# A change to a kernel

A Trainium2 kernel in raw Bass. Each change is traced through the code before it is run; then its result is given, and at the end why.

## The inputs

From the reference program:

~~~python
D_MODEL = 1024
BATCH = 1
SEQ = 512
DEPTH = 1
D_MIX = D_MODEL
D_RET = D_MIX // 2
D_POOL = D_MIX - D_RET
RET_HEADS = 8
RET_HEAD_DIM = D_RET // RET_HEADS
RET_CHUNK = 128
ROPE_BASE = 10000.0
POOL_WINDOWS = (2, 4, 8, 16)
POOL_GROUPS = len(POOL_WINDOWS)
POOL_GROUP_DIM = D_POOL // POOL_GROUPS
D_IN_PROJ = 4 * D_RET + D_POOL
N_EXPERTS = 32
TOP_K = 4
D_EXPERT = D_MODEL
SWIGLU_LIMIT = 7.0
SWIGLU_ALPHA = 1.702
PLE_DIM = 256
NORM_EPS = 1e-5
GN_EPS = 1e-5
CHUNK = 64
ROPE_THETA = 10000.0
RMS_EPS = 1e-6
NEG_INF = -1e30
A_HEADS = 8
A_HEAD_DIM = 64
A_WIDTH = A_HEADS * A_HEAD_DIM
IDX_HEADS = 8
IDX_DIM = 64
IDX_ROPE_DIM = 32
TOPK_MAX = 256
SPARSE_Q_BLOCK = 32
B_HEADS = 8
B_NOPE_DIM = 64
B_ROPE_DIM = 32
B_QK_DIM = B_NOPE_DIM + B_ROPE_DIM
B_V_DIM = 64
B_WIDTH = B_HEADS * B_V_DIM
Q_LORA = 384
KV_LORA = 256
DENSE_Q_BLOCK = 128
D_MIX_2 = A_WIDTH + B_WIDTH
_drawn_inputs = setup_inputs
def setup_inputs(seed=0):
    out = dict(first_inputs(seed))
    for name, value in second_inputs(seed + 1).items():
        if name != "x":
            out[name + "_2"] = value
    return out
def setup_inputs(seed=0):
    import zlib
    import numpy as np
    out = dict(_drawn_inputs(seed))
    spreads = {}
    factors = {'expert_b_gate_up': 5.548,
     'expert_b_down': 6.203,
     'norm_ple_w': 8.0,
     'norm_gain_2': 6.672,
     'a_q_norm_2': 8.0,
     'a_k_norm_2': 8.0,
     'b_q_latent_norm_2': 8.0,
     'b_kv_latent_norm_2': 8.0,
     'b_q_norm_2': 8.0,
     'b_k_norm_2': 8.0}
    for name, (base, spread) in spreads.items():
        noise = np.random.default_rng([zlib.crc32(name.encode()), seed]).standard_normal(out[name].shape)
        drawn = base * np.exp(spread * noise) if base else spread * noise
        out[name] = __import__('jax').numpy.asarray(drawn.astype(out[name].dtype))
    for name, factor in factors.items():
        out[name] = (out[name] * factor).astype(out[name].dtype)
    return out
~~~

## The kernel

This version passes the check below. Parts that the changes do not touch are left out, as marked.

~~~python
from contextlib import ExitStack
import numpy as np
import concourse.bass as bass
from concourse import mybir
F32 = mybir.dt.float32
F32R = mybir.dt.float32r
BF16 = mybir.dt.bfloat16
I32 = mybir.dt.int32
U32 = mybir.dt.uint32
ALU = mybir.AluOpType
ACT = mybir.ActivationFunctionType
X = mybir.AxisListType.X
ds = bass.ds
P = 128
S, D = 512, 1024
NT = S // P
KD = D // P
HEADS, DH = 8, 64
D_RET = HEADS * DH
WINDOWS = (2, 4, 8, 16)
PAD = max(WINDOWS)
E, TOPK = 32, 4
LIMIT, ALPHA = 7.0, 1.702
PLE = 256
NITEM = 48
EPS1, EPS2 = 1e-5, 1e-6
NEG = -1e30
TAKEN = -3e38
KEEP = 128
Q_LORA, KV_LORA = 384, 256
DQ_B = 96
HALF_A, HALF_I = DH // 2, 16
C_QA, C_KA, C_VA, C_GA, C_QI = 0, 512, 1024, 1536, 2048
C_KI, C_WI, C_CQ, C_CKV, C_KR, C_GB = 2560, 2624, 2632, 3016, 3272, 3304
# ... lines 35 to 37 left out
INDEX_TURN = (2, 2)
INDEX_SCORES = ((2, 3), (3, 0), (3, 0), (3, 1), (3, 2), (3, 3))
T_IX, T_QA, T_KA, T_LAT, T_B = 0, 5, 9, 13, 18
TWO_PI = 2 * np.pi
PI_A = 6.28125
PI_B = float(np.float32(np.floor((TWO_PI - PI_A) * 2 ** 21) / 2 ** 21))
PI_C = float(np.float32(TWO_PI - PI_A - PI_B))
ROUND = 12582912.0
class Cols:
    def __init__(self, **widths):
        self.at, self.n = {}, 0
        for name, w in widths.items():
            self.at[name] = (self.n, self.n + w)
            self.n += w
CONST = Cols(ident=P, causal=S, ustrict=P, ones=P, chunkbias=S, cos_a=NT * HALF_A, sin_a=NT * HALF_A,
             cos_i=NT * HALF_I, sin_i=NT * HALF_I, gq=NT * HEADS, gk=NT * HEADS, invw=4 * PAD,
             invfreq=HALF_A, iota32=E, iota48=NITEM, pmod=1, tok=NT)
SMALL = Cols(g_mix=KD, gn_w=4, pool_scale=4, g_ple=KD, gain2=KD, bq_lat=3, bkv_lat=2, router_b=E,
# ... lines 56 to 83 left out
def build_program(nc, d):
    ctx = ExitStack()
    with ctx:
        def sb(name, shape, dt=F32):
            return ctx.enter_context(nc.sbuf_tensor("sb_" + name, shape, dt))
        def sem(name):
            return ctx.enter_context(nc.semaphore(name))
        def dram(name, shape, dt=F32):
            return nc.dram_tensor("scratch_" + name, shape, dt, kind="Internal").ap()
# ... lines 93 to 95 left out
        wbuf = sb("wbuf", [P, 2, KD * 512])
# ... lines 97 to 101 left out
        xrows = sb("xrows", [P, NT * D])
# ... lines 103 to 110 left out
        bank = [ctx.enter_context(nc.psum_tensor(f"bank{i}", [P, 512], F32)) for i in range(8)]
        C = {k: cst[:, a:b] for k, (a, b) in CONST.at.items()}
        M = {k: sml[:, a:b] for k, (a, b) in SMALL.at.items()}
# ... lines 114 to 117 left out
        def stat(n, dt=F32):
            a = taken[0]
            taken[0] += n
            assert taken[0] <= 512
            v = st[:, a:a + n]
            return v if dt == F32 else v.bitcast(dt)
# ... lines 124 to 155 left out
        sin1 = scr[:, 128:256].rearrange("p (t f) -> p t f", t=NT)
        ang = scr[:, 256:384]
        turns = scr[:, 384:512]
        ctmp = scr[:, 512:640]
        yzero = scr[:, 1024:1024 + D]
        onehot = scr[:, 0:512].rearrange("p (a e) -> p a e", e=E)
        prod = scr[:, 512:1024].rearrange("p (a e) -> p a e", e=E)
        cmp48 = scr[:, 1024:1024 + NITEM * E].rearrange("p (i e) -> p i e", e=E)
        route = scr[:, 2560:3072]
        logits = route[:, 0:128].rearrange("p (t e) -> p t e", e=E)
        member = route[:, 128:256].rearrange("p (t e) -> p t e", e=E)
        gdense = route[:, 256:384].rearrange("p (t e) -> p t e", e=E)
        nblk, incl, base = route[:, 384:416], route[:, 416:448], route[:, 448:480]
        more = route[:, 480:512]
        gT = xrows[0:E, 0:S]
        bdown = wbuf[0:E, 0, 3072:4096]
        braw = wbuf[0:E, 0, 0:2048]
        bparts = grow[0:96, :].bitcast(BF16)
        bpart2 = wbuf[0:E, 1, 0:1024].bitcast(BF16)
        bpart3 = wbuf[0:E, 1, 1024:2048].bitcast(BF16)
        gu_w = [ring[:, c * 2048:(c + 1) * 2048] for c in range(8)]
        dn_w = [ring[:, 16384 + c * 2048:16384 + (c + 1) * 2048].rearrange("p (j n) -> p j n", j=2) for c in range(4)]
        xg, gate_s, up_s, sig_s = (xrows[:, i * 1024:(i + 1) * 1024] for i in range(4))
        y_s = scr[:, 2048:3072]
        def part(name, n, at, words):
            return nc.alloc_sbuf_tensor_at("sb_" + name, [P, n], F32R, offset=at + 4 * words)
        x_hi = part("x_hi", KD * S, xcols_at, 0)[:, :].rearrange("p (k s) -> p k s", k=KD)
        x_lo = part("x_lo", NT * D, xrows_at, 0)[:, :].rearrange("p (t n) -> p t n", t=NT)
        dense_hi = [[part(f"dense_hi{b}{i}", 1024, ring_at, at + i * 1024) for i in range(2)]
                    for b, at in enumerate((12288, NT * D_IN2))]
        dense_lo = [[part(f"dense_lo{b}{i}", 1024, ring_at, at + 2048 + i * 1024) for i in range(2)]
                    for b, at in enumerate((12288, NT * D_IN2))]
        w_hi = [part("w_hi0", 2048, wbuf_at, 0), part("w_hi1", 2048, wbuf_at, 2048), part("w_hi2", 2048, xcols_at, 2048)]
        w_lo = [part("w_lo0", 2048, wbuf_at, 4096), part("w_lo1", 2048, wbuf_at, 6144), part("w_lo2", 2048, h_at, 0)]
        xgT_hi, xgT_lo = part("xgT_hi", 1024, xcols_at, 0), part("xgT_lo", 1024, xcols_at, 1024)
        actT_hi, actT_lo = part("actT_hi", 1024, scr_at, 0), part("actT_lo", 1024, scr_at, 1024)
# ... lines 192 to 210 left out
        krow = xcols[:, 5 * S + 768:5 * S + 1536]
        kbT = xrows[:, :].rearrange("p (a s) -> p a s", a=HEADS)
        sS = [scr[:, i * 512:(i + 1) * 512] for i in range(3)]
        index_acc = [scr[:, 0:512], scr[:, 512:1024], ring[:, o2 + 8704:o2 + 9216]]
# ... lines 215 to 218 left out
        def out_gate(g):
            c = (C_GA, C_GB)[g // 4]
            return pr2[:, g % 4, c:c + 512]
        def qbT(hd):
            return pr2[:, hd, C_KA:C_KA + S] if hd < 4 else qiT[:, hd - 4, :]
# ... lines 224 to 226 left out
        h_dram = dram("h", [S, D])
# ... lines 228 to 244 left out
        h_half_st = sem("h_half_st")
# ... lines 246 to 266 left out
        rows_st = sem("rows_st")
# ... lines 268 to 273 left out
        gT_done = sem("gT_done")
        gT_ev = sem("gT_ev")
        bd_ld = sem("bd_ld")
        bd_done = sem("bd_done")
        bd_ev = sem("bd_ev")
        braw_ld = sem("braw_ld")
        bsplit = sem("bsplit")
        bp_ld = sem("bp_ld")
# ... lines 282 to 287 left out
        w_hi_rdy = sem("w_hi_rdy")
        w_lo_rdy = sem("w_lo_rdy")
        w_used = sem("w_used")
# ... lines 291 to 345 left out
        norm_T = sem("norm_T")
# ... lines 347 to 350 left out
        gu_ld = [sem(f"gu_ld{i}") for i in range(8)]
        dn_ld = [sem(f"dn_ld{i}") for i in range(4)]
        plain_cols = [sem(f"plain_cols{i}") for i in range(2)]
        x_ld = [sem(f"x_ld{i}") for i in range(NT)]
        SQ = {"mix": 0, "moe": 1, "ple": 2, "fin": 3, "two": 4}
        NORM = {"mix": 0, "moe": 1, "ple": 2, "two": 3}
        B_MIX, B_POOL, B_RET, B_PLE, B_TWO, B_OUT = 0, 8, 12, 16, 24, 32
        block = ctx.enter_context(nc.Block())
        def in_cols(ap, n, w=512):
            return ap[:, n * 512:n * 512 + w].rearrange("(k p) n -> p k n", p=P)
        IN_ORDER = (0, 1, 4, 2, 3)
        chunks = [(in_cols(d["w_in"], n), 8, 512) for n in IN_ORDER]
        chunks += [(in_cols(d["w_out"], n), 8, 512) for n in range(2)]
        L_PLE = len(chunks)
# ... lines 365 to 369 left out
        L_UQ = len(chunks)
# ... lines 371 to 374 left out
        def dense_no(L):
            return L if L < L_UQ else L - 2
        def step_used(m):
            return 7 * (m // 4) + (m % 4 + 1 if m % 4 < 3 else 7)
        def result_done(q, t):
            return 7 * q + 4 + t
        def step_chunk(m):
            q = m // 4
            L = q if q < L_UQ else q + 2
            return L, int(L >= L_IN2), chunks[L][2]
        def chunk_used(L):
            if L in (L_UQ, L_UQ + 1):
                return (qb_done if L == L_UQ else kv_done), NT
            return dense_lo_rdy, 4 * (dense_no(L) + 1)
        def wview(L):
            _, k, w = chunks[L]
            return wbuf[:, L % 2, 0:k * w].rearrange("p (k n) -> p k n", k=k)
        @block.sync
        def _(sp):
            def load_chunk(L):
                if L >= 2:
                    used, n = chunk_used(L - 2)
                    sp.wait_ge(used, n)
                sp.dma_start(wview(L), chunks[L][0]).then_inc(w_ld[L % 2], 16)
            sp.wait_ge(x_ld[NT - 1], 16)
            for L in range(L_PLE):
                load_chunk(L)
            sp.wait_ge(dense_lo_rdy, 4 * L_PLE)
            sp.dma_start(braw, d["expert_b_gate_up"]).then_inc(braw_ld, 16)
            sp.dma_start(bdown, d["expert_b_down"]).then_inc(bd_ld, 16)
            def load_gu(e, c):
                sp.dma_start(gu_w[c], d["expert_w_gate_up"][ds(e, 1), c * P:(c + 1) * P, :].rearrange("o p n -> p (o n)")
                             ).then_inc(gu_ld[c], 16)
            def load_dn(e, c):
                sp.dma_start(dn_w[c], d["expert_w_down"][ds(e, 1), c * 256:(c + 1) * 256, :]
                             .rearrange("o (j p) n -> p (o j) n", p=P)).then_inc(dn_ld[c], 16)
            sp.wait_ge(wo_ev, 8)
            for c in range(8):
                load_gu(0, c)
            for c in range(4):
                load_dn(0, c)
            sp.wait_ge(item_rdy, 1)
            last = sp.value_load(last_item[0:1, 0:1], min_val=E - 1, max_val=NITEM - 2)
            e1 = sp.value_load(item_ei[0:1, 1:2], min_val=0, max_val=E - 1)
            for c in range(8):
                sp.wait_ge(w_lo_rdy, c + 1)
                load_gu(e1, c)
            with sp.Fori(1, last) as i:
                e_next = sp.value_load(item_ei[0:1, ds(i + 1, 1)], min_val=0, max_val=E - 1)
                for c in range(8):
                    sp.wait_ge(w_lo_rdy, 12 * i + (c - 3))
                    load_gu(e_next, c)
                e = sp.value_load(item_ei[0:1, ds(i, 1)], min_val=0, max_val=E - 1)
                for c in range(4):
                    sp.wait_ge(w_lo_rdy, 12 * i + (c + 5))
                    load_dn(e, c)
            e_last = sp.value_load(item_ei[0:1, ds(last, 1)], min_val=0, max_val=E - 1)
            for c in range(4):
                sp.wait_ge(w_lo_rdy, 12 * last + (c + 5))
                load_dn(e_last, c)
            sp.wait_ge(w_lo_rdy, 12 * last + 10)
            sp.dma_start(p_rows, d["p"].rearrange("(t p) n -> p t n", p=P)).then_inc(p_ld, 16)
            sp.dma_start(plew, d["ple_proj_w"].rearrange("(k p) n -> p k n", p=P)).then_inc(plew_ld, 16)
            sp.wait_ge(w_used, 12 * last + 12)
            sp.dma_start(h[:, 0:2, :], h_dram[0:2 * P, :].rearrange("(t p) n -> p t n", p=P)).then_inc(h_half_ld, 16)
            sp.wait_ge(yg_ld[NT - 1], 16 * TOPK)
            load_chunk(L_PLE)
            load_chunk(L_PLE + 1)
            for L in range(L_IN2, L_OUT2):
                load_chunk(L)
            sp.wait_ge(h_st, 16)
            sp.wait_ge(silu_rdy, 8)
            sp.dma_start(h[:, :, :], h_dram.rearrange("(t p) n -> p t n", p=P)).then_inc(h_ld, 16)
            for L in range(L_OUT2, len(chunks)):
                load_chunk(L)
        @block.tensor
        def _(pe):
            def to_cols(first, src, b0):
                for k in range(KD):
                    b = bank[b0 + k % 4]
                    if k >= 4:
                        pe.wait_ge(lo_ev, first + k - 3)
                    for t in range(NT):
                        mm = pe.transpose(b[:, t * P:(t + 1) * P], src(k, t), ident)
                    mm.then_inc(cols_done, 1)
            def norm_to_cols(n, first):
                pe.wait_ge(norm_rows, NT * (NORM[n] + 1))
                to_cols(first, lambda k, t: xr[:, t, k * P:(k + 1) * P], 4)
                pe.wait_ge(lo_ev, first + KD)
            def chunk_ready(L):
                pe.wait_ge(w_ld[L % 2], 16 * (L // 2 + 1))
            def dense_rows(L, lhs, t, b, cols=None):
                wv = wview(L)
                k_n, w = wv.shape[1], wv.shape[2]
                a, z = cols or (0, w)
                for k in range(k_n):
                    mm = pe.matmul(b[:, 0:z - a], lhs[:, k, t * P:(t + 1) * P], wv[:, k, a:z],
                                   start=(k == 0), stop=(k == k_n - 1))
                return mm
# ... lines 474 to 516 left out
            def scores(hd):
                a, lo = hd // 2, 64 * (hd % 2)
                for j in range(NT):
                    n = 4 * hd + j
                    if n >= 4:
                        pe.wait_ge(sc_ev, n - 3)
                    pe.matmul(bank[j][:, 0:S - j * P], qkT[lo:lo + 64, 1, a, j * P:(j + 1) * P],
                              qkT[lo:lo + 64, 0, a, j * P:S], start=True, stop=True).then_inc(sc_done, 1)
            def values(hd):
                pe.wait_ge(sc_ev, 4 * hd + 4)
                for i in range(NT):
                    for j in range(i + 1):
                        mm = pe.matmul(bank[4 + i][:, hd * DH:(hd + 1) * DH], scT[:, hd % 2, j, i * P:(i + 1) * P],
                                       proj[:, j, 2 * D_RET + hd * DH:2 * D_RET + (hd + 1) * DH],
                                       start=(j == 0), stop=(j == i))
                return mm
# ... lines 533 to 554 left out
            for k in range(KD):
# ... lines 556 to 558 left out
                for t in range(NT):
                    mm = pe.transpose(b[:, t * P:(t + 1) * P], xr[:, t, k * P:(k + 1) * P], ident)
                mm.then_inc(norm_T, 1)
            pe.wait_ge(plain_cols[0], 4)
            pe.wait_ge(plain_cols[1], 4)
# ... lines 564 to 579 left out
            for t in range(NT):
                mm = pe.transpose(bank[3][0:E, t * P:(t + 1) * P], gdense[:, t, :], ident)
            mm.then_inc(gT_done, 1)
            pe.wait_ge(gT_ev, 1)
            pe.wait_ge(bd_ld, 16)
            for n in range(2):
                for t in range(NT):
                    if n:
                        pe.wait_ge(bd_ev, t + 1)
                    pe.matmul(bank[4 + t][:, :], gT[:, t * P:(t + 1) * P], bdown[:, n * 512:(n + 1) * 512],
                              start=True, stop=True).then_inc(bd_done, 1)
            def item_T(i):
                pe.wait_ge(xg_ld, 16 * i + 16)
                for k in range(KD):
                    mm = pe.transpose(bank[6 + k // 4][:, k % 4 * P:(k % 4 + 1) * P], xg[:, k * P:(k + 1) * P], ident)
                mm.then_inc(xgT_done, 1)
            def act_T(i):
                pe.wait_ge(act_rdy, i + 1)
                for k in range(KD):
                    mm = pe.transpose(bank[6 + k // 4][:, k % 4 * P:(k % 4 + 1) * P], up_s[:, k * P:(k + 1) * P], ident)
                mm.then_inc(actT_done, 1)
            def three_passes(outs, hi, lo, w_h, w_l, first, last):
                for a, w, start, stop in ((hi, w_h, first, False), (hi, w_l, False, False), (lo, w_h, False, last)):
                    for n, b in enumerate(outs):
                        mm = pe.matmul(b[:, :], a, w[:, n * 512:(n + 1) * 512], start=start, stop=stop)
                return mm
            def gate_up(i, m, turn, mid=None):
                pe.wait_ge(xgT_ev, i + 1)
                for c in range(KD):
                    pe.wait_ge(w_lo_rdy, m + (c + 1))
                    three_passes(bank[0:4], xgT_hi[:, c * P:(c + 1) * P], xgT_lo[:, c * P:(c + 1) * P],
                                 w_hi[(c + turn) % 3], w_lo[(c + turn) % 3], c == 0, False).then_inc(w_used, 1)
                    if c == 3 and mid:
                        mid()
                pe.wait_ge(sel_rdy, i + 1)
                for n in range(4):
                    mm = pe.matmul(bank[n][:, :], sel_e[:, :], bparts[:, n * 512:(n + 1) * 512], start=False, stop=True)
                mm.then_inc(gu_done, 1)
            def down(i, m, turn):
                pe.wait_ge(actT_ev, i + 1)
                pe.wait_ge(y_free, i + 1)
                for c in range(4):
                    pe.wait_ge(w_lo_rdy, m + (c + 1))
                    for j in range(2):
                        k = 2 * c + j
                        mm = three_passes(bank[4:6], actT_hi[:, k * P:(k + 1) * P], actT_lo[:, k * P:(k + 1) * P],
                                          w_hi[(c + turn) % 3][:, j * D:(j + 1) * D], w_lo[(c + turn) % 3][:, j * D:(j + 1) * D],
                                          k == 0, k == KD - 1)
                    mm.then_inc(w_used, 1)
            pe.wait_ge(bd_ev, 8)
            pe.wait_ge(place_rdy, 1)
            last = pe.value_load(last_item[0:1, 0:1], min_val=E - 1, max_val=NITEM - 2)
            item_T(0)
            pe.wait_ge(bp_ld, 32)
            pe.wait_ge(bsplit, 3)
            gate_up(0, 0, 0)
# ... lines 636 to 669 left out
            norm_to_cols("two", B_TWO)
            def turn(n, blk):
                b = bank[4 + n % 2]
                if n >= 2:
                    pe.wait_ge(turn_ev, n - 1)
                for t in range(NT):
                    mm = pe.transpose(b[:, t * P:(t + 1) * P], blk[:, t, :], ident)
                mm.then_inc(turn_done, 1)
            def index_scores(q):
                for u in range(4 * q, 4 * q + 4):
                    t, hd = 1 + u // HEADS, u % HEADS
                    lo = 64 * (hd % 2)
                    if u >= 2:
                        pe.wait_ge(ix_relu, u - 1)
                    pe.matmul(bank[6 + u % 2][:, 0:P * (t + 1)], qiT[lo:lo + 64, hd // 2, t * P:(t + 1) * P],
                              kiT[lo:lo + 64, 0:P * (t + 1)], start=True, stop=True).then_inc(ix_done, 1)
            def turn_qk(w):
                pe.wait_ge(qa_rdy, w + 1)
                for b in range(4):
                    turn((T_QA, T_KA)[w] + b, pr2[:, :, w * 512 + b * P:w * 512 + (b + 1) * P])
# ... lines 690 to 711 left out
            def turn_heads(t, w):
                pe.wait_ge(qb_rdy, 2 * t + w + 1)
                pe.wait_ge(k_ev, t + 1)
                for half in range(2):
                    n = T_B + 4 * t + 2 * w + half
                    pe.wait_ge(turn_ev, n - 1)
                    for a in range(4):
                        hd = 4 * half + a
                        mm = pe.transpose(bank[6 + half][0:DQ_B, a * P:(a + 1) * P],
                                          (qrow, krow)[w][:, hd * DQ_B:(hd + 1) * DQ_B], ident)
                    mm.then_inc(turn_done, 1)
# ... lines 723 to 736 left out
            def unit(u):
                att, t, hd = u // 32, u // 8 % 4, u % 8
                return att, t, hd, P * (t + 1)
# ... lines 740 to 752 left out
            def at_T(u):
                att, t, hd, w = unit(u)
                pe.wait_ge(at_exp, u + 1)
                if u >= 2:
                    pe.wait_ge(pT2_ev, u - 1)
                for j in range(t + 1):
                    mm = pe.transpose(bank[2 + u % 2][:, j * P:(j + 1) * P], sS[u % 3][:, j * P:(j + 1) * P], ident)
                mm.then_inc(pT2_done, 1)
            def at_values(u):
                att, t, hd, w = unit(u)
                pe.wait_ge(pT2_ev, u + 1)
                g = u // 8
                if hd == 0 and g:
                    pe.wait_ge(o_ev, g)
                for j in range(t + 1):
                    v = pr2[:, j, (C_VA, C_QI)[att] + hd * DH:(C_VA, C_QI)[att] + (hd + 1) * DH]
                    mm = pe.matmul(bank[4][:, hd * DH:(hd + 1) * DH], sPT[u % 2][:, j, :], v,
                                   start=(j == 0), stop=(j == t))
                mm.then_inc(pv_done, 1)
# ... lines 772 to 781 left out
            to_cols(B_OUT, lambda k, t: pr2[:, t, (C_QA + k * P if k < 4 else C_CQ + (k - 4) * P):][:, 0:P], 0)
            pe.wait_ge(lo_ev, B_OUT + KD)
            for n in range(2):
                for step in range(4):
                    dense_step(L_OUT2 + n, step, bank[4 * (1 - n):4 * (1 - n) + 4])
        @block.scalar
        def _(act):
            def copy(out, in_, scale=1.0):
                return nc.scalar.activation(out, in_, ACT.Copy, scale=scale)
            def squares(n, rdy):
                for t in range(NT):
                    act.wait_ge(*rdy(t))
                    ins = nc.scalar.activation(xr[:, t, :], h[:, t, :], ACT.Square, accum_out=sumsq[:, t:t + 1])
                    ins.then_inc(norm_sq, 1)
            def high_part(n, k, b, gain=1.0):
                act.wait_ge(cols_done, n + 1)
                copy(x_hi[:, k, :], b[:, :], gain).then_inc(hi_ev, 1)
            def high_parts(first, b0, gain=None):
                for k in range(KD):
                    high_part(first + k, k, bank[b0 + k % 4], gain[:, k:k + 1] if gain is not None else 1.0)
            def cast_dense(m):
                L, b, w = step_chunk(m)
                if m % 4 == 0:
                    act.wait_ge(w_ld[L % 2], 16 * (L // 2 + 1))
                if m >= 2:
                    act.wait_ge(dense_done, step_used(m - 2))
                copy(dense_hi[b][m % 2][:, 0:2 * w].rearrange("p (k n) -> p k n", k=2),
                     wview(L)[:, 2 * (m % 4):2 * (m % 4) + 2, :]).then_inc(dense_hi_rdy, 1)
# ... lines 810 to 824 left out
            for j, n in enumerate(IN_ORDER):
                for step in range(4):
                    if j < 4 and step == 3:
                        for t in range(NT):
                            act.wait_ge(dense_done, result_done(j, t))
                            dst = uT[:, t, PAD:] if n == 4 else proj[:, t, n * 512:(n + 1) * 512]
                            copy(dst, bank[4 * (j % 2) + t][:, :]).then_inc(proj_ev, 1)
                    if (j, step) == (1, 0):
                        act.wait_ge(trig_in, 1)
# ... lines 834 to 840 left out
            for n in range(8):
                act.wait_ge(qkT_done, n + 1)
                copy(qkT[:, n // 4, n % 4, :], bank[4 * (1 - n // 4) + n % 4][:, :]).then_inc(qkT_ev, 1)
            for g in range(4):
                high_part(B_POOL + g, 4 + g, bank[g], M["pool_scale"][:, g:g + 1])
# ... lines 846 to 853 left out
                cast_dense(m)
            squares("moe", lambda t: (wo_ev, NT + t + 1))
            act.wait_ge(norm_rows, 2 * NT)
            act.dma_start(xn_dram.rearrange("(t p) n -> p t n", p=P), xr).then_inc(rows_st, 16)
            for k in range(0, KD, 2):
                act.wait_ge(norm_T, k + 1)
                copy(xc[:, k, :], bank[4 + k % 4][:, :]).then_inc(plain_cols[0], 1)
            act.wait_ge(bsplit, 3)
            act.dma_start(bparts[32:64, :], bpart2).then_inc(bp_ld, 16)
            act.dma_start(bparts[64:96, :], bpart3).then_inc(bp_ld, 16)
            act.wait_ge(gexp_in, 1)
            for t in range(NT):
                ins = nc.scalar.activation(gates[:, t * 4:(t + 1) * 4], top8[:, t * 8:t * 8 + 4], ACT.Exp,
                                           bias=negv0[:, t:t + 1], accum_out=gsum[:, t:t + 1])
            act.drain().then_inc(gexp, 1)
            act.wait_ge(gT_done, 1)
            act.wait_ge(rows_st, 16)
            copy(gT, bank[3][0:E, :]).then_inc(gT_ev, 1)
            act.wait_ge(bd_ev, 8)
            act.dma_start(h_dram[0:2 * P, :].rearrange("(t p) n -> p t n", p=P), h[:, 0:2, :]).then_inc(h_half_st, 16)
            def chunk_src(c):
                return gu_w[c] if c < 8 else dn_w[c - 8].rearrange("p j n -> p (j n)")
            def cast_w(i, c, m, turn):
                act.wait_ge((gu_ld + dn_ld)[c], 16 * i + 16)
                if not isinstance(m, int) or m >= 3:
                    act.wait_ge(w_used, m - 2)
                copy(w_hi[(c + turn) % 3][:, :], chunk_src(c)).then_inc(w_hi_rdy, 1)
            def cols_hi(i, done, ev, dst):
                act.wait_ge(done, i + 1)
                copy(dst[:, 0:512], bank[6][:, :])
                copy(dst[:, 512:1024], bank[7][:, :])
                act.drain().then_inc(ev, 1)
            def sigmoid(i):
                act.wait_ge(g_rdy, i + 1)
                nc.scalar.activation(sig_s, gate_s, ACT.Sigmoid, scale=ALPHA).then_inc(sig_rdy, 1)
            def store_y(i, used):
                act.wait_ge(w_used, used)
                copy(y_s[:, 0:512], bank[4][:, :])
                copy(y_s[:, 512:1024], bank[5][:, :])
                act.drain().then_inc(y_free, 1)
                act.dma_start(y_dram[ds(i * P, P), :], y_s).then_inc(y_st, 16)
            def item(i):
                m = 12 * i - 4
                for c in range(3):
                    cast_w(i, c, m + c, 2)
                if not isinstance(i, int):
                    store_y(i - 2, 12 * i - 4)
                for c in range(3, 7):
                    cast_w(i, c, m + c, 2)
                cols_hi(i - 1, actT_done, actT_hi_ev, actT_hi)
                cast_w(i, 7, m + 7, 2)
                for c in (8, 9, 10):
                    cast_w(i - 1, c, m + c, 2)
                cols_hi(i + 1, xgT_done, xgT_hi_ev, xgT_hi)
                sigmoid(i)
                cast_w(i - 1, 11, m + 11, 2)
                if not isinstance(i, int):
                    act.wait_ge(y_st, 16 * i - 16)
            act.nop().then_inc(y_free, 1)
            act.wait_ge(item_rdy, 1)
            last = act.value_load(last_item[0:1, 0:1], min_val=E - 1, max_val=NITEM - 2)
            for c in range(3):
                cast_w(0, c, c, 0)
            cols_hi(0, xgT_done, xgT_hi_ev, xgT_hi)
            for c in range(3, 8):
                cast_w(0, c, c, 0)
            cols_hi(1, xgT_done, xgT_hi_ev, xgT_hi)
            sigmoid(0)
            item(1)
            with act.Fori(2, last + 1) as i:
                item(i)
            for c in (8, 9):
                cast_w(last, c, 12 * last + c, 0)
            store_y(last - 1, 12 * last + 8)
            cols_hi(last, actT_done, actT_hi_ev, actT_hi)
            for c in (10, 11):
                cast_w(last, c, 12 * last + c, 0)
            act.wait_ge(y_st, 16 * last)
            store_y(last, 12 * last + 12)
# ... lines 933 to 935 left out
            for k in range(2):
                act.wait_ge(pT_done, k + 1)
                copy(p_cols[:, k, :], bank[k][:, :]).then_inc(pT_ev, 1)
            for g in range(8):
                act.wait_ge(pp_done, g + 1)
                copy(pproj[:, g, :], bank[g % 4][:, :]).then_inc(pp_ev, 1)
            squares("ple", lambda t: (combined, t + 1))
            cast_dense(28)
# ... lines 944 to 961 left out
            act.wait_ge(norm_rows, NT * (NORM["two"] + 1))
            act.dma_start(h_dram.rearrange("(t p) n -> p t n", p=P), h[:, :, :]).then_inc(h_st, 16)
            high_parts(B_TWO, 4, M["gain2"])
            def turned(n, dst, gain=1.0):
                act.wait_ge(turn_done, n + 1)
                copy(dst, bank[4 + n % 2][:, :], gain).then_inc(turn_ev, 1)
            def index_relu(q):
                for u in range(4 * q, 4 * q + 4):
                    t = 1 + u // HEADS
                    act.wait_ge(ix_done, u + 1)
                    if u >= 2:
                        act.wait_ge(ix_acc, u - 1)
                    nc.scalar.activation(ix_rel[u % 2][:, 0:P * (t + 1)], bank[6 + u % 2][:, 0:P * (t + 1)], ACT.Relu
                                         ).then_inc(ix_relu, 1)
            def projected(j):
                n = IN2_ORDER[j]
                w = min(512, D_IN2 - n * 512)
                for t in range(NT):
                    act.wait_ge(dense_done, result_done(dense_no(L_IN2 + j), t))
                    copy(pr2[:, t, n * 512:n * 512 + w], bank[t][:, 0:w]).then_inc(pr2_ev, 1)
            def squares_qk(w):
                act.wait_ge(pr2_ev, 4 * (IN2_ORDER.index(w) + 1))
                nc.scalar.activation(hspill[:, 0:2048].rearrange("p (t n) -> p t n", t=NT), pr2[:, :, w * 512:(w + 1) * 512],
                                     ACT.Square).then_inc(qk_sq, 1)
# ... lines 986 to 1021 left out
            def turned_heads(t, w):
                for half in range(2):
                    n = T_B + 4 * t + 2 * w + half
                    act.wait_ge(turn_done, n + 1)
                    if w:
                        dst = kbT[:, 4 * half:4 * half + 4, t * P:(t + 1) * P]
                    elif half:
                        dst = qiT[:, :, t * P:(t + 1) * P]
                    else:
                        dst = pr2[:, :, C_KA + t * P:C_KA + (t + 1) * P]
                    copy(dst[0:DQ_B], bank[6 + half][0:DQ_B, :].rearrange("p (a n) -> p a n", a=4)).then_inc(turn_ev, 1)
            def squares_b(n, row):
                if n:
                    act.wait_ge(bsq_used, n)
                nc.scalar.activation(bsq, row.rearrange("p (a n) -> p a n", a=HEADS), ACT.Square).then_inc(bsq_rdy, 1)
            def latent_step(u):
# ... lines 1038 to 1040 left out
                if step == 0 and t < NT:
                    act.wait_ge(qb_done, t + 1)
                    copy(qrow[:, 0:512], bank[6][:, :])
                    copy(qrow[:, 512:768], bank[7][:, 0:256]).then_inc(qb_ev, 1)
                    act.wait_ge(qb_ev, t + 1)
                    squares_b(2 * t, qrow)
# ... lines 1047 to 1061 left out
            def unit(u):
                t = u // 8 % 4
                return t, P * (t + 1)
            def exponentials(u):
                t, w = unit(u)
                act.wait_ge(at_s, u + 1)
                nc.scalar.activation(sS[u % 3][:, 0:w], sS[u % 3][:, 0:w], ACT.Exp, bias=nmax[:, u % 4:u % 4 + 1],
                                     scale=-1.0, accum_out=rs_all[:, u % 16:u % 16 + 1]).then_inc(at_exp, 1)
            def at_copy(u):
                t, w = unit(u)
                act.wait_ge(pT2_done, u + 1)
                if u >= 2:
                    act.wait_ge(pv_done, u - 1)
                copy(sPT[u % 2][:, 0:t + 1, :], bank[2 + u % 2][:, 0:w].rearrange("p (j n) -> p j n", j=t + 1)
                     ).then_inc(pT2_ev, 1)
# ... lines 1077 to 1095 left out
        def _(dve):
            v = nc.vector
            D_ = dve.drain
            asked = [0]
            def ask_rsqrt():
                asked[0] += 1
                dve.drain().then_inc(sums_rdy, 1)
            def get_rsqrt():
                dve.wait_ge(rstd_rdy, asked[0])
            def rsqrt_mean():
                ask_rsqrt()
                get_rsqrt()
            def by_tile(n, apply):
                base = NT * SQ[n]
                dve.wait_ge(norm_sq, base + 1)
                ask_rsqrt()
                for t in range(NT):
                    rdy = asked[0]
                    if t + 1 < NT:
                        dve.wait_ge(norm_sq, base + t + 2)
                        ask_rsqrt()
                    dve.wait_ge(rstd_rdy, rdy)
                    apply(t)
            def norm_to_rows(n, gain=None):
                def apply(t):
                    if gain is None:
                        ins = v.tensor_scalar(xr[:, t, :], h[:, t, :], rstd[:, t:t + 1], None, ALU.mult)
                    else:
                        ins = v.scalar_tensor_tensor(out=xr[:, t, :], in0=h[:, t, :], scalar=rstd[:, t:t + 1],
                                                     in1=gain, op0=ALU.mult, op1=ALU.mult)
                    ins.then_inc(norm_rows, 1)
                by_tile(n, apply)
            def rest(n, k, b, gain=None):
                dve.wait_ge(hi_ev, n + 1)
                src = b[:, :].rearrange("p (t n) -> p t n", t=NT)
                out = x_lo[:, :, k * P:(k + 1) * P]
                hi = x_hi[:, k, :].bitcast(F32).rearrange("p (t n) -> p t n", t=NT)
                if gain is None:
                    ins = v.tensor_tensor(out, src, hi, ALU.subtract)
                else:
                    ins = v.scalar_tensor_tensor(out=out, in0=src, scalar=gain, in1=hi, op0=ALU.mult, op1=ALU.subtract)
                ins.then_inc(lo_ev, 1)
            def rests(first, b0, gain=None):
                for k in range(KD):
                    rest(first + k, k, bank[b0 + k % 4], gain[:, k:k + 1] if gain is not None else None)
            def rest_dense(m):
                L, b, w = step_chunk(m)
                if m % 4 == 0:
                    dve.wait_ge(w_ld[L % 2], 16 * (L // 2 + 1))
                dve.wait_ge(dense_hi_rdy, m + 1)
                if m >= 2:
                    dve.wait_ge(dense_done, step_used(m - 2))
                hi, lo = (a[b][m % 2][:, 0:2 * w].rearrange("p (k n) -> p k n", k=2) for a in (dense_hi, dense_lo))
                v.tensor_tensor(lo, wview(L)[:, 2 * (m % 4):2 * (m % 4) + 2, :], hi.bitcast(F32), ALU.subtract
                                ).then_inc(dense_lo_rdy, 1)
            def rope(x1, x2, cos, sin, t):
                v.tensor_tensor(t[0], x1, cos, ALU.mult)
                v.tensor_tensor(t[1], x2, sin, ALU.mult)
                v.tensor_tensor(t[2], x2, cos, ALU.mult)
                v.tensor_tensor(t[3], x1, sin, ALU.mult)
                D_()
                v.tensor_tensor(x1, t[0], t[1], ALU.subtract)
                return v.tensor_tensor(x2, t[2], t[3], ALU.add)
            def over(ap, axis, n):
                u = ap.unsqueeze(axis)
                shape = list(u.shape)
                shape[axis] = n
                return u.to_broadcast(shape)
# ... lines 1164 to 1235 left out
            for t in range(NT):
                v.tensor_tensor(yc[t], y[t], over(mu[:, t * 8:(t + 1) * 8], 2, DH), ALU.subtract).then_inc(gn_mid, 1)
            for t in range(NT):
                dve.wait_ge(gn_sq, t + 1)
# ... lines 1240 to 1261 left out
            for k in range(1, KD, 2):
                dve.wait_ge(norm_T, k + 1)
                v.tensor_copy(xc[:, k, :], bank[4 + k % 4][:, :]).then_inc(plain_cols[1], 1)
            dve.wait_ge(braw_ld, 16)
# ... lines 1266 to 1308 left out
            D_()
            v.tensor_scalar(last_item, incl[:, E - 1:E], 1.0, None, ALU.subtract)
            v.tensor_tensor(base, incl, nblk, ALU.subtract)
            v.tensor_tensor(cmp48, over(incl, 1, NITEM), over(C["iota48"], 2, E), ALU.is_le)
            D_()
# ... lines 1314 to 1326 left out
            v.tensor_copy(tok_i, C["tok"])
            D_()
            v.tensor_copy(slot_u, slotf)
            D_()
            v.tensor_scalar(place_u, slot_u, 7, None, ALU.logical_shift_right)
            v.tensor_scalar(idx8[:, 0:16], slot_u, P - 1, None, ALU.bitwise_and)
            D_()
            v.tensor_copy(placef, place_u)
            v.tensor_copy(slotf, idx8[:, 0:16])
            D_()
            v.scalar_tensor_tensor(out=placef, in0=slotf, scalar=float(NITEM), in1=placef, op0=ALU.mult, op1=ALU.add)
            D_()
            v.tensor_copy(place_u, placef)
            dve.drain().then_inc(place_rdy, 1)
            dve.drain().then_inc(item_rdy, 1)
            for g in range(8):
                n, t = g // 4, g % 4
                dve.wait_ge(bd_done, g + 1)
                hv = h[:, t, n * 512:(n + 1) * 512]
                v.tensor_tensor(hv, hv, bank[4 + t][:, :], ALU.add).then_inc(bd_ev, 1)
            def pick(i):
                v.tensor_scalar(sel_e[:, :], item_e[0:96, ds(i, 1)].to_broadcast([96, P]), C["pmod"][0:96, :], None,
                                ALU.is_equal).then_inc(sel_rdy, 1)
            def rest_w(i, c, m, turn):
                dve.wait_ge((gu_ld + dn_ld)[c], 16 * i + 16)
                dve.wait_ge(w_hi_rdy, m + 1)
                if not isinstance(m, int) or m >= 3:
                    dve.wait_ge(w_used, m - 2)
                src = gu_w[c] if c < 8 else dn_w[c - 8].rearrange("p j n -> p (j n)")
                v.tensor_tensor(w_lo[(c + turn) % 3][:, :], src, w_hi[(c + turn) % 3][:, :].bitcast(F32), ALU.subtract).then_inc(w_lo_rdy, 1)
            def cols_lo(i, hi_ev, ev, hi, lo):
                dve.wait_ge(hi_ev, i + 1)
                for n in range(2):
                    cut = slice(n * 512, (n + 1) * 512)
                    v.tensor_tensor(lo[:, cut], bank[6 + n][:, :], hi[:, cut].bitcast(F32), ALU.subtract)
                dve.drain().then_inc(ev, 1)
            def clamp(i):
                dve.wait_ge(gu_done, i + 1)
                for n in range(4):
                    pair = bank[n][:, :].rearrange("p (n two) -> p n two", two=2)
                    v.tensor_scalar(gate_s[:, n * 256:(n + 1) * 256].unsqueeze(2), pair[:, :, 0:1], LIMIT, None, ALU.min)
                dve.drain().then_inc(g_rdy, 1)
                for n in range(4):
                    pair = bank[n][:, :].rearrange("p (n two) -> p n two", two=2)
                    v.tensor_scalar(up_s[:, n * 256:(n + 1) * 256].unsqueeze(2), pair[:, :, 1:2], LIMIT, -LIMIT, ALU.min, ALU.max)
                dve.drain().then_inc(gu_ev, 1)
            def up_times_gate():
                v.scalar_tensor_tensor(out=up_s, in0=up_s, scalar=1.0, in1=gate_s, op0=ALU.add, op1=ALU.mult)
            def times_sigmoid(i):
                dve.wait_ge(sig_rdy, i + 1)
                v.tensor_tensor(up_s, up_s, sig_s, ALU.mult).then_inc(act_rdy, 1)
            pick(0)
            last = dve.value_load(last_item[0:1, 0:1], min_val=E - 1, max_val=NITEM - 2)
            dve.wait_ge(h_half_st, 16)
            dve.wait_ge(bp_ld, 32)
            for c in range(3):
                rest_w(0, c, c, 0)
            cols_lo(0, xgT_hi_ev, xgT_ev, xgT_hi, xgT_lo)
            for c in range(3, 8):
                rest_w(0, c, c, 0)
            clamp(0)
            cols_lo(1, xgT_hi_ev, xgT_ev, xgT_hi, xgT_lo)
            pick(1)
            with dve.Fori(1, last + 1) as i:
                m = 12 * i - 4
                rest_w(i, 0, m, 2)
                up_times_gate()
                rest_w(i, 1, m + 1, 2)
                D_()
                times_sigmoid(i - 1)
                for c in range(2, 6):
                    rest_w(i, c, m + c, 2)
                cols_lo(i - 1, actT_hi_ev, actT_ev, actT_hi, actT_lo)
                for c in (6, 7):
                    rest_w(i, c, m + c, 2)
                for c in (8, 9, 10):
                    rest_w(i - 1, c, m + c, 2)
                clamp(i)
                cols_lo(i + 1, xgT_hi_ev, xgT_ev, xgT_hi, xgT_lo)
                pick(i + 1)
                rest_w(i - 1, 11, m + 11, 2)
            up_times_gate()
            D_()
            times_sigmoid(last)
            for c in (8, 9):
                rest_w(last, c, 12 * last + c, 0)
            cols_lo(last, actT_hi_ev, actT_ev, actT_hi, actT_lo)
            for c in (10, 11):
                rest_w(last, c, 12 * last + c, 0)
            def combine(t):
                dve.wait_ge(yg_ld[t], 16 * TOPK)
                for a in range(4 * t, 4 * t + 4):
                    ins = v.scalar_tensor_tensor(out=h[:, t, :], in0=ygat[:, a, :], scalar=gates[:, a:a + 1], in1=h[:, t, :],
                                                 op0=ALU.mult, op1=ALU.add)
                    if a % 4 < 3:
                        D_()
                ins.then_inc(combined, 1)
            def ask_norm(t):
                dve.wait_ge(norm_sq, NT * SQ["ple"] + t + 1)
                ask_rsqrt()
            def ple_rows(t):
                get_rsqrt()
                v.tensor_scalar(xr[:, t, :], h[:, t, :], rstd[:, t:t + 1], None, ALU.mult).then_inc(norm_rows, 1)
# ... lines 1430 to 1442 left out
            def gated(g):
                n, t = g // 4, g % 4
                hv = h[:, t, n * 512:(n + 1) * 512]
                dve.wait_ge(plg_sig, g + 1)
                v.tensor_tensor(pproj[:, g, :], pproj[:, g, :], gate_sig[t], ALU.mult)
                D_()
                v.tensor_tensor(hv, hv, pproj[:, g, :], ALU.add).then_inc(ple_ev, 1)
# ... lines 1450 to 1458 left out
            def final(t):
                v.scalar_tensor_tensor(out=h[:, t, :], in0=h[:, t, :], scalar=rstd[:, t:t + 1], in1=grow[:, :],
                                       op0=ALU.mult, op1=ALU.mult).then_inc(final_rdy, 1)
# ... lines 1462 to 1472 left out
            def index_heads():
                rope(xk[:, :, 0:16], xk[:, :, 16:32], ci, si, k4)
                rope(xi[:, :, :, 0:16], xi[:, :, :, 16:32], over(ci, 2, HEADS), over(si, 2, HEADS), i4)
                v.tensor_scalar(wi_s.rearrange("p (t a) -> p t a", t=NT), pr2[:, :, C_WI:C_WI + 8], float((64 * 8) ** -0.5), None, ALU.mult)
                v.tensor_copy(ki2[:, :, 0:64], xk)
                v.tensor_copy(ki2[:, :, 64:128], xk)
                dve.drain().then_inc(ix_rdy, 1)
                v.tensor_copy(selbias[:, 0, 0:P], C["chunkbias"][:, S - P:S])
# ... lines 1481 to 1536 left out
            def latent_norms():
                for j, (c, n) in enumerate(((C_CQ, Q_LORA), (C_CKV, KV_LORA))):
                    x = pr2[:, :, c:c + n]
                    v.tensor_tensor(x, x, over(lat_sum[:, j * NT:(j + 1) * NT], 2, n), ALU.mult).then_inc(lat_rdy, 1)
# ... lines 1541 to 1574 left out
            def head_rows(w):
                return (qrow, krow)[w].rearrange("p (a n) -> p a n", a=HEADS)
            def sum_squares(t, w):
                dve.wait_ge(bsq_rdy, 2 * t + w + 1)
                v.tensor_reduce(mu[:, 8 * w:8 * w + 8], bsq, X, ALU.add).then_inc(bsq_used, 1)
                ask_rsqrt()
            def turn_row(t, w):
                r = head_rows(w)
                rope(r[:, :, 64:80], r[:, :, 80:96], over(ci[:, t, :], 1, HEADS), over(si[:, t, :], 1, HEADS), brot
                     ).then_inc(qb_rdy, 1)
                D_()
# ... lines 1586 to 1603 left out
            def at_mask(u):
                att, t = u // 32, u // 8 % 4
                w = P * (t + 1)
                dve.wait_ge(at_done, u + 1)
                if u >= 3:
                    dve.wait_ge(pT2_done, u - 2)
                bias = selbias[:, t, 0:w] if att == 0 else C["chunkbias"][:, S - w:S]
                v.tensor_tensor_reduce(sS[u % 3][:, 0:w], bank[(0, 1, 5)[u % 3]][:, 0:w], bias, -float((DH, DQ_B)[att]) ** -0.5, 3e38,
                                       ALU.add, ALU.min, nmax[:, u % 4:u % 4 + 1])
                dve.drain().then_inc(at_s, 1)
# ... lines 1614 to 1648 left out
        def _(pool):
            g_ = nc.gpsimd
            D_ = pool.drain
            done, means = [0], [0]
            def rsqrt_mean(out, sums, n, eps):
                done[0] += 1
                pool.wait_ge(sums_rdy, done[0])
                g_.tensor_scalar(out, sums, 1.0 / n, eps, ALU.mult, ALU.add).then_inc(mean_rdy, 1)
                means[0] += 1
                pool.wait_ge(mean_rdy, means[0])
                g_.tensor_tensor(out, out, minus_half[:, 0:out.shape[1]], ALU.pow).then_inc(rstd_rdy, 1)
# ... lines 1660 to 1668 left out
            def rsqrt_tiles(eps):
                for t in range(NT):
                    rsqrt_mean(rstd[:, t:t + 1], sumsq[:, t:t + 1], D, eps)
# ... lines 1672 to 1677 left out
            for g, w in enumerate(WINDOWS):
# ... lines 1679 to 1687 left out
                D_()
                g_.tensor_tensor(uT[:, g, PAD:], mean[:, PAD:], uT[:, g, PAD:], ALU.subtract).then_inc(pooled, 1)
                D_()
            for t in range(NT):
# ... lines 1692 to 1700 left out
            pool.wait_ge(idx_ld, 16)
            pool.wait_ge(rows_st, 16)
            pool.wait_ge(gT_ev, 1)
            pool.wait_ge(bd_done, 8)
            def gather(i):
                g_.tensor_copy(idx_cur, idx_all[:, ds(i, 1)])
                D_()
                pool.indirect_dma_start(out=xg, out_offset=None, in_=xn_dram[:, :],
                                        in_offset=bass.IndirectOffsetOnAxis(ap=idx_cur.bitcast(U32), axis=0)
                                        ).then_inc(xg_ld, 16)
# ... lines 1711 to 1754 left out
INPUTS = ("x", "p", "positions", "w_in", "w_out", "pool_w", "norm_moe_w", "router_w", "expert_w_gate_up",
          "expert_b_gate_up", "expert_w_down", "expert_b_down", "ple_gate_w", "ple_proj_w", "final_norm_w",
          "w_in_2", "w_uq_2", "w_ukv_2", "w_out_2", "small", "constants")
def kernel(**inputs):
# ... lines 1759 to 1761 left out
    def cols(v):
        return v.reshape(-1, P).T
    def rows(v):
        return np.broadcast_to(v.reshape(1, -1), (P, v.size))
# ... lines 1766 to 1780 left out
    for name in INPUTS:
        v = np.ascontiguousarray(one[name])
        arrays["in_" + name] = v
        args[name] = nc.dram_tensor("in_" + name, v.shape, mybir.dt.from_np(v.dtype), kind="ExternalInput").ap()
    args["out"] = nc.dram_tensor("out_rows", (S, D), F32, kind="ExternalOutput").ap()
# ... lines 1786 to 1789 left out
~~~

## The check

Each version is built for the chip and then run in the instruction-level simulator with its race detector on. The run must end, and the outputs must be finite and agree with the reference within bounds. A version can fail by a data race, a semaphore race, a deadlock, NaN or inf, wrong values, a read of memory that it has not written, or a refusal by the build. The simulator fills memory that was never written with NaN and refuses most reads of bytes that still belong to an earlier tile.

## Change 1, to the kernel above

~~~diff
--- before.py
+++ after.py
@@ -168,7 +168,7 @@
         nblk, incl, base = route[:, 384:416], route[:, 416:448], route[:, 448:480]
         more = route[:, 480:512]
         gT = xrows[0:E, 0:S]
-        bdown = wbuf[0:E, 0, 3072:4096]
+        bdown = xrows[0:E, D:2 * D]
         braw = wbuf[0:E, 0, 0:2048]
         bparts = grow[0:96, :].bitcast(BF16)
         bpart2 = wbuf[0:E, 1, 0:1024].bitcast(BF16)
@@ -401,7 +401,6 @@
                 load_chunk(L)
             sp.wait_ge(dense_lo_rdy, 4 * L_PLE)
             sp.dma_start(braw, d["expert_b_gate_up"]).then_inc(braw_ld, 16)
-            sp.dma_start(bdown, d["expert_b_down"]).then_inc(bd_ld, 16)
             def load_gu(e, c):
                 sp.dma_start(gu_w[c], d["expert_w_gate_up"][ds(e, 1), c * P:(c + 1) * P, :].rearrange("o p n -> p (o n)")
                              ).then_inc(gu_ld[c], 16)
@@ -413,6 +412,8 @@
                 load_gu(0, c)
             for c in range(4):
                 load_dn(0, c)
+            sp.wait_ge(rows_st, 16)
+            sp.dma_start(bdown, d["expert_b_down"]).then_inc(bd_ld, 16)
             sp.wait_ge(item_rdy, 1)
             last = sp.value_load(last_item[0:1, 0:1], min_val=E - 1, max_val=NITEM - 2)
             e1 = sp.value_load(item_ei[0:1, 1:2], min_val=0, max_val=E - 1)
@@ -866,11 +867,6 @@
                 ins = nc.scalar.activation(gates[:, t * 4:(t + 1) * 4], top8[:, t * 8:t * 8 + 4], ACT.Exp,
                                            bias=negv0[:, t:t + 1], accum_out=gsum[:, t:t + 1])
             act.drain().then_inc(gexp, 1)
-            act.wait_ge(gT_done, 1)
-            act.wait_ge(rows_st, 16)
-            copy(gT, bank[3][0:E, :]).then_inc(gT_ev, 1)
-            act.wait_ge(bd_ev, 8)
-            act.dma_start(h_dram[0:2 * P, :].rearrange("(t p) n -> p t n", p=P), h[:, 0:2, :]).then_inc(h_half_st, 16)
             def chunk_src(c):
                 return gu_w[c] if c < 8 else dn_w[c - 8].rearrange("p j n -> p (j n)")
             def cast_w(i, c, m, turn):
@@ -878,6 +874,13 @@
                 if not isinstance(m, int) or m >= 3:
                     act.wait_ge(w_used, m - 2)
                 copy(w_hi[(c + turn) % 3][:, :], chunk_src(c)).then_inc(w_hi_rdy, 1)
+            for c in range(2):
+                cast_w(0, c, c, 0)
+            act.wait_ge(gT_done, 1)
+            act.wait_ge(rows_st, 16)
+            copy(gT, bank[3][0:E, :]).then_inc(gT_ev, 1)
+            act.wait_ge(bd_ev, 8)
+            act.dma_start(h_dram[0:2 * P, :].rearrange("(t p) n -> p t n", p=P), h[:, 0:2, :]).then_inc(h_half_st, 16)
             def cols_hi(i, done, ev, dst):
                 act.wait_ge(done, i + 1)
                 copy(dst[:, 0:512], bank[6][:, :])
@@ -912,8 +915,7 @@
             act.nop().then_inc(y_free, 1)
             act.wait_ge(item_rdy, 1)
             last = act.value_load(last_item[0:1, 0:1], min_val=E - 1, max_val=NITEM - 2)
-            for c in range(3):
-                cast_w(0, c, c, 0)
+            cast_w(0, 2, 2, 0)
             cols_hi(0, xgT_done, xgT_hi_ev, xgT_hi)
             for c in range(3, 8):
                 cast_w(0, c, c, 0)
@@ -1339,6 +1341,16 @@
             v.tensor_copy(place_u, placef)
             dve.drain().then_inc(place_rdy, 1)
             dve.drain().then_inc(item_rdy, 1)
+            def rest_w(i, c, m, turn):
+                dve.wait_ge((gu_ld + dn_ld)[c], 16 * i + 16)
+                dve.wait_ge(w_hi_rdy, m + 1)
+                if not isinstance(m, int) or m >= 3:
+                    dve.wait_ge(w_used, m - 2)
+                src = gu_w[c] if c < 8 else dn_w[c - 8].rearrange("p j n -> p (j n)")
+                v.tensor_tensor(w_lo[(c + turn) % 3][:, :], src, w_hi[(c + turn) % 3][:, :].bitcast(F32), ALU.subtract).then_inc(w_lo_rdy, 1)
+            dve.wait_ge(bp_ld, 32)
+            for c in range(2):
+                rest_w(0, c, c, 0)
             for g in range(8):
                 n, t = g // 4, g % 4
                 dve.wait_ge(bd_done, g + 1)
@@ -1347,13 +1359,6 @@
             def pick(i):
                 v.tensor_scalar(sel_e[:, :], item_e[0:96, ds(i, 1)].to_broadcast([96, P]), C["pmod"][0:96, :], None,
                                 ALU.is_equal).then_inc(sel_rdy, 1)
-            def rest_w(i, c, m, turn):
-                dve.wait_ge((gu_ld + dn_ld)[c], 16 * i + 16)
-                dve.wait_ge(w_hi_rdy, m + 1)
-                if not isinstance(m, int) or m >= 3:
-                    dve.wait_ge(w_used, m - 2)
-                src = gu_w[c] if c < 8 else dn_w[c - 8].rearrange("p j n -> p (j n)")
-                v.tensor_tensor(w_lo[(c + turn) % 3][:, :], src, w_hi[(c + turn) % 3][:, :].bitcast(F32), ALU.subtract).then_inc(w_lo_rdy, 1)
             def cols_lo(i, hi_ev, ev, hi, lo):
                 dve.wait_ge(hi_ev, i + 1)
                 for n in range(2):
@@ -1378,9 +1383,7 @@
             pick(0)
             last = dve.value_load(last_item[0:1, 0:1], min_val=E - 1, max_val=NITEM - 2)
             dve.wait_ge(h_half_st, 16)
-            dve.wait_ge(bp_ld, 32)
-            for c in range(3):
-                rest_w(0, c, c, 0)
+            rest_w(0, 2, 2, 0)
             cols_lo(0, xgT_hi_ev, xgT_ev, xgT_hi, xgT_lo)
             for c in range(3, 8):
                 rest_w(0, c, c, 0)
~~~

### Trace

1. The diff, hunk by hunk.
   - `bdown` moves from `wbuf[0:E, 0, 3072:4096]` to `xrows[0:E, D:2 * D]`, partitions 0-31, words 1024-2047.
   - SP loses the early `bdown` DMA.
   - SP gains `sp.wait_ge(rows_st, 16)` and that DMA (`bd_ld`) after the twelve expert-0 loads.
   - ACT: the gT copy, the `bd_ev` wait and the `h_dram` half store move below two new casts, `cast_w(0, 0..1)`, which write `w_hi[0]` and `w_hi[1]`.
   - ACT: the later loop of three casts shrinks to `cast_w(0, 2, 2, 0)`.
   - DVE: `rest_w`, the `bp_ld` wait and `rest_w(0, 0..1)` move ahead of the `bd_ev` loop; `rest_w(0, 2, 2, 0)` stays after `h_half_st`.

2. Are the early casts safe in `wbuf`? `w_hi0` is words 0-2047, where `braw` lies; `w_hi1` is words 2048-4095, which held the old `bdown`. ACT has already passed `act.wait_ge(bsplit, 3)`, placed before the `bparts` DMAs, as the guard on the split of `braw`. With `bdown` gone from word 3072, `w_hi1` has no printed reader left. `cast_w` waits `gu_ld[c]` at 16, and m = 0, 1 skip the `w_used` wait because no earlier trip used the slot.

3. Are the early rests safe? `w_lo0` is words 4096-6143, exactly `bpart2` and `bpart3`. `dve.wait_ge(bp_ld, 32)` now precedes them, and both DMAs reading those bytes must complete for 32. `w_lo1` is words 6144-8191, clear of `braw`, `bpart2` and `bpart3`. `w_lo2` lies in `h[:, 0:2, :]`, and its rest still follows `h_half_st`. Each rest waits `w_hi_rdy` 1, then 2.

4. Can the new order lock? ACT casts 0 and 1 need only `gu_ld`, issued by SP after `wo_ev` 8. DVE then meets `w_hi_rdy` 2 and goes on to `bd_done`. PE needs `gT_ev` from ACT (after `gT_done` and `rows_st`) and `bd_ld` from SP (after `rows_st`, issued by ACT much earlier). PE makes `bd_done`, DVE makes `bd_ev`, ACT passes 8 and stores half of `h`, and DVE passes `h_half_st`. No cycle. Counts: `w_hi_rdy` and `w_lo_rdy` reach 3 after the third chunk as before, so PE's `m + (c + 1)` thresholds stand.

5. The operand is legal: `bdown` and `gT` both start at partition 0, span 32 partitions, and feed a 512-column matmul into one bank.

6. Who overwrites the new `bdown`? Words 1024-2047 are `gate_s`, written by `clamp(0)` on DVE after the loop that waits `bd_done` up to 8. PE has then read it. The gather writes only words 0-1023 and itself waits `bd_done` 8.

7. Who still reads those bytes when the DMA writes them? The words are the t = 1 row of `xr`, the normalized rows: the code guards the `gT` write at words 0-511 of `xrows` with `rows_st`, the store out of `xr`. Two reader groups exist. The first is `act.dma_start(xn_dram..., xr).then_inc(rows_st, 16)`, covered by SP's wait. The second is PE: `for k in range(KD)`, `for t in range(NT)`, `pe.transpose(..., xr[:, t, k * P:(k + 1) * P], ident)`. At t = 1, k = 0 it reads words 1024-1151; at k = 4, words 1536-1663; at k = 7, words 1920-2047, all partitions.

8. Does anything make SP wait for those transposes? Their signal is `norm_T`. Before the new DMA, SP's waits are `x_ld`, the chunk-use semaphores, `dense_lo_rdy`, `wo_ev` 8 and `rows_st` 16. The store behind `rows_st` is issued after `norm_rows` 8, and only afterwards does ACT reach `act.wait_ge(norm_T, k + 1)`. So `rows_st` can stand at 16 with `norm_T` at 0. The wait on `item_rdy` comes after the DMA in SP's stream. The twelve earlier loads are not waited on, and the Trainium skill's DMA page orders DMAs only by completion semaphores, so their queue time proves nothing.

9. Were older writers to `xrows` better covered? The gT copy waits `gT_done`, which PE raises after these transposes. The gather waits `gT_ev`. DVE has waited `norm_T` itself. Only the moved DMA has no such edge. A correct value in a typical timing is likely, since the transposes are short, but the pair is unordered.

10. Weighing: the casts, counts and slot reuse close. The remaining fault is the SP DMA write of `xrows[0:32, 1024:2048]` against PE's reads of `xr[:, 1, :]`, unordered by any printed wait. The SP stream is fully printed, so omitted lines cannot add one there. A race report on that pair is the forecast; a pass would require a detector that sees only accesses overlapping in time.

Verdict before the run: it fails with a data race (chance of passing: 17 in 100).

### Result

The version failed with a data race.

~~~text
RaceCondition: Single-core race (core 0)
WRITE(sb_xrows) without proper synchronization with prior op READ(sb_xrows) which is PE instruction #870, but this WRITE is only synchronized with PE instructions through #868. The current op is SDMA packets on HWDGE queue of SP (qSPDynamicHW) engines 0,1,2,3,4,5,6,7,8,9,10,11,12,13,14,15 (#20 on engine 0).
Prior Instruction I-1379 :  PE Matmult out=[dt.float32@bank4_set+128:[[512, 128], [1, 128]]] in=[dt.float32@sb_cst_set:[[2037, 128], [1, 128]], dt.float32@sb_xrows_set+1024:[[4096, 128], [1, 128]]] start_tensor_calc=True stop_tensor_calc=True is_transpose=True tile_size=(128, 128) tile_position=(0, 0) 
Current Instruction I-101 :  SP DMACopy wait:S[rows_st]>=16 out=[dt.float32@sb_xrows_set+1024:[[4096, 32], [1, 1024]]] in=[dt.float32@in_expert_b_down_set:[[1024, 32], [1, 1024]]] queue=qSPDynamicHW mode=Copy oob_is_err=True cce_op=AluOpType.bypass single_packet=False ant_dge_precooked=True  update:S[bd_ld]+=16
~~~

## Trying a fix

Steps 7 and 8 found it. I-101 is SP's `bdown` DMA, waiting only `rows_st`>=16; I-1379, PE #870, is the k = 0, t = 1 transpose at `xrows` word 1024. PE is ordered only through #868. SP needs `norm_T` at `KD`, covering all eight k reads.

~~~diff
--- before.py
+++ after.py
@@ -414,4 +414,5 @@
                 load_dn(0, c)
             sp.wait_ge(rows_st, 16)
+            sp.wait_ge(norm_T, KD)
             sp.dma_start(bdown, d["expert_b_down"]).then_inc(bd_ld, 16)
             sp.wait_ge(item_rdy, 1)
~~~

PE raises `norm_T` once per k, on the last transpose, so 8 puts every read of `xr[:, 1, :]` before the DMA; `rows_st` still covers the store. PE reaches 8 without the `bdown` load, and the expert-0 loads are already issued, so no new cycle appears. The remaining risk is a second fault in the early casts, or an access to those bytes in a left-out line. Both look unlikely from the printed waits. Chance of passing: 90 in 100.

The patched version passed the check.

The run confirms that SP's wait for `norm_T` at `KD` closes the race and that no second fault fails this check; the patched version was not run on a chip. The patch cures the fault. It gives up only the overlap of the `bdown` load with PE's transposes of `xr`; the move into `xrows` and the early casts and rests stay. That PE reaches 8 without the `bdown` load rests partly on left-out lines just before and inside the transpose loop; the patched run ended, which bears it out.

## Why change 1 failed

The rule is that a write must be ordered after every earlier read of the bytes it replaces, and `rows_st` speaks for ACT's store, not for the transposes of step 7. It comes from the message and the code. In the starting kernel `bdown` lay in `wbuf`, so this DMA touched no `xr` bytes. The Trainium skill's TensorE page says matmuls complete in program order, so one increment on the last transpose of each k is enough. On a chip nothing orders the pair either, so if the DMA landed first the transposes would read bias values; no run shows this.

The trace in hindsight. The forecast was right, and steps 7 and 8 decided it; both hold. The patched version keeps the early casts and rests, and its pass settles for the simulator the closings of steps 2, 3, 4 and 6. Step 2 took the split behind `bsplit` from left-out lines, as it signalled with "as the guard".

To carry over. When a write moves into a buffer that is still read, list every reader of those bytes and check that the write is ordered after each, for example by a completion signal from that reader, by a later signal that is itself ordered after the read, or, where the reader is the writing engine itself, by an explicit drain; a semaphore from one reader (here the row store) does not by itself cover another (here the transposes).
